# A change to a kernel

A Trainium2 kernel in Tile for eight cores. Each change is traced through the code before it is run; then its result is given, and at the end why.

## The inputs

From the reference program:

~~~python
D_MODEL = 1024
BATCH = 1
SEQ = 512
DEPTH = 1
PLE_DIM = 256
EPS = 1e-6
SSD_HEADDIM = 64
SSD_INNER = D_MODEL
SSD_HEADS = SSD_INNER // SSD_HEADDIM
SSD_GROUPS = 2
SSD_STATE = 128
SSD_CONV = 4
SSD_CHUNK = 128
SSD_CONV_CH = SSD_INNER + 2 * SSD_GROUPS * SSD_STATE
CONF_CH = D_MODEL
CONF_KERNEL = 31
OFF_XBC = SSD_INNER
OFF_DT = OFF_XBC + SSD_CONV_CH
OFF_GLU = OFF_DT + SSD_HEADS
OFF_GATE = OFF_GLU + 2 * CONF_CH
N_IN = OFF_GATE + 2 * D_MODEL
N_GROUPS = 4
EXPERTS_PER_GROUP = 8
N_EXPERTS = N_GROUPS * EXPERTS_PER_GROUP
TOP_K = 2
D_EXPERT = 512
MOE_BLOCK = 256
kernel_name = 'hybrid_ssd_conformer_hmoe_block'
~~~

The reference program's inputs, by name, type and shape, before any split over the cores:

~~~text
x: bfloat16 [1, 512, 1024]
p: bfloat16 [1, 1, 512, 256]
norm_mix_g: bfloat16 [1, 1024]
w_in: bfloat16 [1, 1024, 6672]
ssd_conv_w: bfloat16 [1, 4, 1536]
ssd_conv_b: bfloat16 [1, 1536]
ssd_dt_bias: bfloat16 [1, 16]
ssd_a_log: bfloat16 [1, 16]
ssd_d: bfloat16 [1, 16]
ssd_norm_g: bfloat16 [1, 1024]
w_ssd_out: bfloat16 [1, 1024, 1024]
conf_dw_w: bfloat16 [1, 31, 1024]
conf_dw_b: bfloat16 [1, 1024]
conf_ln_g: bfloat16 [1, 1024]
conf_ln_b: bfloat16 [1, 1024]
w_conf_out: bfloat16 [1, 1024, 1024]
w_o: bfloat16 [1, 1024, 1024]
norm_ffn_g: bfloat16 [1, 1024]
router_group_w: bfloat16 [1, 1024, 4]
router_group_b: bfloat16 [1, 4]
router_expert_w: bfloat16 [1, 1024, 32]
router_expert_b: bfloat16 [1, 32]
expert_w_gate: bfloat16 [1, 32, 1024, 512]
expert_w_up: bfloat16 [1, 32, 1024, 512]
expert_w_down: bfloat16 [1, 32, 512, 1024]
norm_ple_g: bfloat16 [1, 1024]
w_ple_gate: bfloat16 [1, 1024, 1024]
w_ple_proj: bfloat16 [1, 256, 1024]
final_norm_g: bfloat16 [1024]
~~~

## The kernel

This version passes the check below.

~~~python
from contextlib import ExitStack
import numpy as np
import concourse.bass as bass
from concourse import mybir
BF = mybir.dt.bfloat16
F16 = mybir.dt.float16
F32 = mybir.dt.float32
I32 = mybir.dt.int32
U32 = mybir.dt.uint32
AF = mybir.ActivationFunctionType
OP = mybir.AluOpType
AX = mybir.AxisListType
SH = ("core_a", "core_b", "hbm")
EPS = 1e-6
CAP = 96
SX = 2.0 ** -6
SC = 2.0 ** -4
SY = 2.0 ** -8
NE = 4
NTH = -(-512 // CAP) - 1
NPE, NDV, NPO = 18, 10, 3
def input_shard_spec():
    return {
        "p": (None, None, SH, None),
        "expert_w_gate": (None, SH, None, None),
        "expert_w_up": (None, SH, None, None),
        "expert_w_down": (None, SH, None, None),
    }
def kernel(tc, ins, outs):
    nc = tc.nc
    V, A, P, T, S = nc.vector, nc.scalar, nc.gpsimd, nc.tensor, nc.sync
    GR = [list(range(8))]
    with ExitStack() as es:
        sb = es.enter_context(tc.sbuf_pool(name="sb", bufs=1))
        ps = es.enter_context(tc.psum_pool(name="ps", bufs=1))
        cur = [0]
        SZ = {BF: 2, F16: 2, F32: 4, I32: 4, U32: 4}
        def al(name, shape, dt, at=None):
            n = SZ[dt]
            for s in shape[1:]:
                n *= s
            n = (n + 31) // 32 * 32
            if at is None:
                off = cur[0]
                cur[0] += n
            else:
                off = at[0]
                at[0] += n
            return sb.tile(shape, dt, name=name, offset=off)
        def acc(name="acc"):
            return ps.tile([128, 512], F32, name=name, tag="acc", bufs=4)
        def tpt(dt, name="tp"):
            return ps.tile([128, 1024], dt, name=name, tag="tp", bufs=2)
        def smt(name="sm"):
            return ps.tile([128, 512], F32, name=name, tag="sm", bufs=2)
        recvG = al("recvG", [128, 8, 2, 64], F16)
        recvC = al("recvC", [128, 8, 64], F16)
        recvY = al("recvY", [128, 8, 64], F16)
        sendG = al("sendG", [128, 8, 2, 64], F16)
        sendC = al("sendC", [128, 8, 64], F16)
        sendY = al("sendY", [128, 8, 64], F16)
        assert cur[0] == 8192
        U = al("U", [128, 4, 1024], F16)
        UG = al("UG", [128, 4, 32], F16)
        recvM = al("recvM", [128, 4, 8, 2, 64], F16)
        ms_at = cur[0]
        msend = al("msend", [128, 4, 8, 2, 64], F16)
        gsrc = al("gsrc", [64, 32], F16)
        us_at = cur[0]
        usrc = al("usrc", [64, 1024], F16)
        fsrc = al("fsrc", [64, 1024], BF)
        idb = al("idb", [128, 128], BF)
        idh = al("idh", [128, 128], F16)
        id32 = al("id32", [128, 128], F32)
        tri32 = al("tri32", [128, 128], F32)
        trib = al("trib", [128, 128], BF)
        on32 = al("on32", [128, 128], F32)
        onb = al("onb", [128, 128], BF)
        onm = al("onm", [128, 128], BF)
        half = al("half", [128, 64], F32)
        iotac = al("iotac", [128, CAP], F16)
        iotaci = al("iotaci", [128, CAP], I32)
        iota32 = al("iota32", [64, 32], F32)
        iota32i = al("iota32i", [64, 32], I32)
        epc = al("epc", [128, 2], F32)
        vrow = al("vrow", [8, 128], BF)
        vrow2 = al("vrow2", [48, 128], BF)
        vecs = al("vecs", [128, 56], F32)
        crow = al("crow", [32, 128], BF)
        crow2 = al("crow2", [15, 128], BF)
        cvec = al("cvec", [128, 32], F32)
        svec = al("svec", [128, 15], F32)
        gexp = al("gexp", [128, 6, 8, 64], BF)
        dtb = al("dtb", [128, 2], BF)
        alog = al("alog", [128, 2], BF)
        dsk = al("dsk", [128, 1], BF)
        rbias = al("rbias", [64, 40], BF)
        wrb = al("wrb", [128, 8, 40], BF)
        wr = al("wr", [128, 8, 40], F32)
        xo_at = cur[0]
        xown = al("xown", [64, 1024], BF)
        xTo = al("xTo", [128, 8, 64], BF)
        pown = al("pown", [64, 256], BF)
        pT = al("pT", [128, 2, 64], BF)
        re0 = cur[0]
        wexp = [(al("wg0", [128, 8, 512], BF), al("wu0", [128, 8, 512], BF), al("wd0", [128, 4, 1024], BF))]
        rx = [cur[0]]
        wso = al("wso", [128, 8, 1024], BF)
        wco = al("wco", [128, 8, 1024], BF)
        woo = al("woo", [128, 8, 1024], BF)
        ry = [cur[0]]
        wple_at = [rx[0] + 24576]
        xta = [al(f"xt{t}", [128, 2, 1024], BF) for t in range(2)]
        xt = [xta[t // 2][:, t % 2, :] for t in range(4)]
        NW = ["ga", "gb", "xs", "B", "C", "z", "g1", "g2"]
        win = {n: al("w_" + n, [128, 8, 128], BF) for n in NW}
        wdt = al("wdt", [128, 8, 2], BF)
        uT = [al(f"uT{k}", [128, 512], F16) for k in range(8)]
        dgc = al("dgc", [128, NPE, 128], BF)
        dgs = al("dgs", [128, 12, 128], BF)
        gpad = al("gpad", [128, 544], F16)
        xpad = [al(f"xpad{i}", [128, 520], F16) for i in range(3)]
        thg = al("thg", [128, 512], F32)
        xbc = [al(f"xbc{i}", [128, 512], F16) for i in range(3)]
        sz = al("sz", [128, 512], F32)
        jnk = al("jnk", [128, 1024], BF, at=[cur[0]])
        jnk2 = al("jnk2", [128, 1024], BF, at=[cur[0] + 2048])
        E = al("E", [128, 4, 2, 128], F16)
        Ea = al("Ea", [128, 3, 2, 128], F16)
        sgm = al("sgm", [128, 8, 128], F32)
        dth = al("dth", [128, 8], BF)
        dtl = al("dtl", [128, 8], BF)
        cvd = al("cvd", [128, 512], F32)
        cvp = al("cvp", [128, 512], F32)
        ptm = al("ptm", [128, 512], F32)
        acol = al("acol", [128, 8], F32)
        cbm = al("cbm", [128, 4, 128], F16)
        dgh = al("dgh", [128, 4, 128], BF, at=[cur[0]])
        dgl = al("dgl", [128, 4, 128], BF, at=[cur[0] + 1024])
        Mm = al("Mm", [128, 4, 2, 128], F16)
        Ct = al("Ct", [128, 3, 2, 128], F16)
        xdt = al("xdt", [128, 4, 2, 64], F16)
        xde = al("xde", [128, 4, 2, 64], F16)
        Bt = al("Bt", [128, 4, 128], F16)
        prevs = al("prevs", [128, 3, 128], F16)
        wsrc = al("wsrc", [128, 512], BF)
        stf = al("stf", [128, 3, 128], F32)
        dtp = al("dtp", [128, 4, 2], F32)
        dtn = al("dtn", [128, 4, 2], F32)
        dtv = al("dtv", [128, 4, 2], F32)
        dtsc = al("dtsc", [128, 4, 2], F32)
        dskf = al("dskf", [128, 1], F32)
        trs = al("trs", [128, 128], F32)
        dta = al("dta", [128, 4, 2], F32)
        ea = al("ea", [128, 2], F32)
        cdec = al("cdec", [128, 4, 2], F32)
        ss = al("ss", [128, 4], F32)
        rst = al("rst", [128, 4], F32)
        ytmp = al("ytmp", [128, 512], F32)
        cvh = al("cvh", [128, 31], F32)
        end_y = cur[0]
        with tc.collective(
            replica_groups=GR,
            shared_outs=[recvG[:], recvY[:], recvC[:], U[:], UG[:], recvM[:]],
            sems=9,
        ) as cc:
            sG, sY, sU, sC, sH, *sM = cc.sems
            V.memset(onb[:], 1.0)
            V.memset(on32[:], 1.0)
            V.memset(half[:], -0.5)
            V.memset(wsrc[:], 0.0)
            P.memset(epc[:, 0:1], EPS)
            P.memset(epc[:, 1:2], EPS * SY * SY)
            def sel(out, src, pat, op, base, cm):
                P.affine_select(out=out[:], in_=src[:], pattern=pat, compare_op=op, fill=0.0, base=base, channel_multiplier=cm)
            sel(idb, onb, [[1, 128]], OP.is_equal, 0, -1)
            sel(id32, on32, [[1, 128]], OP.is_equal, 0, -1)
            sel(tri32, on32, [[1, 128]], OP.is_ge, 0, -1)
            sel(trib, onb, [[1, 128]], OP.is_ge, 0, -1)
            P.iota(iotaci[:], pattern=[[1, CAP]], base=1, channel_multiplier=0)
            P.iota(iota32i[:], pattern=[[1, 32]], base=0, channel_multiplier=0)
            P.memset(wrb[:, :, 4:8], 0.0)
            P.memset(rbias[:, 4:8], -1e30)
            P.memset(gpad[:, 0:30], 0.0)
            for i in range(3):
                P.memset(xpad[i][:, 0:3], 0.0)
            xin = ins["x"][0]
            D = S.dma_start
            D(out=vrow[0:8, :], in_=ins["norm_mix_g"][0].rearrange("(c p) -> c p", p=128))
            for t in range(4):
                D(out=xt[t], in_=xin[t * 128:(t + 1) * 128, :])
            pid = S.partition_id()
            grp = pid // 4
            w = ins["w_in"][0].rearrange("(k p) n -> p k n", p=128)
            col = {
                "z": pid * 128, "xs": pid * 128 + 1024, "B": grp * 128 + 2048, "C": grp * 128 + 2304,
                "ga": pid * 128 + 2576, "gb": pid * 128 + 3600, "g1": pid * 128 + 4624, "g2": pid * 128 + 5648,
            }
            coff = [pid * 128, grp * 128 + 1024, grp * 128 + 1280]
            bulk = []
            def chain(d, depth):
                if len(bulk) >= depth:
                    tc.add_manual_dep(d.ins, bulk[-depth].ins.name, mybir.DependencyInfo(mybir.DependencyClass.Sync, mybir.DependencyReason.DATA), reason="throttle")
                bulk.append(d)
            def ld(out, in_):
                chain(S.dma_start(out=out, in_=in_), 3)
            def lw(n):
                chain(D(out=win[n][:], in_=w[:, :, bass.ds(col[n], 128)]), 4)
            def lcw(i):
                D(out=crow2[4 * i:4 * i + 4, :], in_=ins["ssd_conv_w"][0][:, bass.ds(coff[i], 128)])
            def lcb(i):
                D(out=crow2[12 + i:13 + i, :], in_=ins["ssd_conv_b"][0:1, bass.ds(coff[i], 128)])
            lw("xs")
            D(out=crow[0:31, :], in_=ins["conf_dw_w"][0][:, bass.ds(pid * 128, 128)])
            lw("B")
            D(out=wdt[:], in_=w[:, :, bass.ds(pid * 2 + 2560, 2)])
            D(out=crow[31:32, :], in_=ins["conf_dw_b"][0:1, bass.ds(pid * 128, 128)])
            lw("gb")
            D(out=dtb[:], in_=ins["ssd_dt_bias"][0:1, bass.ds(pid * 2, 2)].to_broadcast([128, 2]))
            lcw(0)
            lcw(1)
            lw("ga")
            D(out=alog[:], in_=ins["ssd_a_log"][0:1, bass.ds(pid * 2, 2)].to_broadcast([128, 2]))
            lcw(2)
            lcb(0)
            lw("C")
            lcb(1)
            lcb(2)
            for h in range(2):
                D(out=dsk[h * 64:(h + 1) * 64, :], in_=ins["ssd_d"][0:1, bass.ds(pid * 2 + h, 1)].to_broadcast([64, 1]))
            lw("z")
            D(out=xown[:], in_=xin[bass.ds(pid * 64, 64), :])
            D(out=pown[:], in_=ins["p"][0, 0])
            lw("g1")
            for i, n in enumerate(["ssd_norm_g", "conf_ln_g", "conf_ln_b"]):
                D(out=vrow2[i * 8:(i + 1) * 8, :], in_=ins[n][0].rearrange("(c p) -> c p", p=128))
            lw("g2")
            for i, n in enumerate(["norm_ffn_g", "norm_ple_g"]):
                D(out=vrow2[24 + i * 8:32 + i * 8, :], in_=ins[n][0].rearrange("(c p) -> c p", p=128))
            D(out=vrow2[40:48, :], in_=ins["final_norm_g"].rearrange("(c p) -> c p", p=128))
            small = [
                (rbias[:, 0:4], ins["router_group_b"][0:1, :].to_broadcast([64, 4])),
                (rbias[:, 8:40], ins["router_expert_b"][0:1, :].to_broadcast([64, 32])),
            ]
            def kv(ap):
                return ap.rearrange("(k p) n -> p k n", p=128)
            for wt, n in [(wco, "w_conf_out"), (wso, "w_ssd_out"), (woo, "w_o")]:
                for hh in range(8):
                    ld(wt[:, hh:hh + 1, :], kv(ins[n][0])[:, hh:hh + 1, :])
                    if small and hh % 2:
                        o_, i_ = small.pop(0)
                        D(out=o_, in_=i_)
            ld(wrb[:, :, 0:4], kv(ins["router_group_w"][0]))
            ld(wrb[:, :, 8:40], kv(ins["router_expert_w"][0]))
            def lexp(e, tl):
                for tt, n, kk in zip(tl, ["expert_w_gate", "expert_w_up", "expert_w_down"], [8, 8, 4]):
                    src = kv(ins[n][0, e])
                    for hh in range(4):
                        sl = slice(hh * kk // 4, (hh + 1) * kk // 4)
                        ld(tt[:, sl, :], src[:, sl, :])
            lexp(0, wexp[0])
            def after(b, a):
                tc.add_manual_dep(b.ins, a.ins.name, mybir.DependencyInfo(mybir.DependencyClass.Sync, mybir.DependencyReason.DATA), reason="order")
            def pw_half(out, in_):
                return P.tensor_tensor(out, in_, half[0:in_.shape[0], 0:in_.shape[1]], OP.pow)
            wsrc_ = [wsrc[:]]
            wu_ = acc("wu")
            def warm(n):
                for i in range(n):
                    T.matmul(wu_[:], lhsT=idb[:], rhs=wsrc_[0], start=True, stop=True)
            warm(11)
            pwi = []
            for t in range(4):
                if t % 2 == 0:
                    A.activation(jnk[:], xt[t], AF.Square, scale=1.0 / 32.0, accum_out=ss[:, t:t + 1])
                else:
                    V.scalar_tensor_tensor(jnk2[:], xt[t], 1.0 / 1024.0, xt[t], OP.mult, OP.mult, accum_out=ss[:, t:t + 1])
                if t % 2:
                    sl = slice(t - 1, t + 1)
                    ad = P.tensor_scalar(ss[:, sl], ss[:, sl], EPS, None, OP.add)
                    if pwi:
                        after(ad, pwi[0])
                    pwi.append(pw_half(rst[:, sl], ss[:, sl]))
                    for tt in (t - 1, t):
                        V.tensor_scalar(dgh[:, tt, :], id32[:], rst[:, tt:tt + 1], None, OP.mult)
                        V.scalar_tensor_tensor(dgl[:, tt, :], id32[:], rst[:, tt:tt + 1], dgh[:, tt, :], OP.mult, OP.subtract)
            pv = acc("pv")
            pvb = pv[:].bitcast(BF)
            T.transpose(pvb[:, 0:8], vrow[:], idb[0:8, 0:8])
            A.copy(vecs[:, 0:8], pvb[:, 0:8])
            warm(2)
            for k in range(8):
                tp = ps.tile([128, 512], F32, name="uf", tag=("tp", "sm")[k % 2], bufs=2)
                for t in range(4):
                    o = tp[:, t * 128:(t + 1) * 128]
                    T.matmul(o, lhsT=xt[t][:, k * 128:(k + 1) * 128], rhs=dgh[:, t, :], start=True, stop=False)
                    T.matmul(o, lhsT=xt[t][:, k * 128:(k + 1) * 128], rhs=dgl[:, t, :], start=False, stop=True)
                if k % 2:
                    V.tensor_scalar(uT[k][:], tp[:], vecs[:, k:k + 1], None, OP.mult)
                else:
                    A.activation(uT[k][:], tp[:], AF.Copy, scale=vecs[:, k:k + 1])
            V.memset(onm[:], 1.0 / 1024.0)
            P.tensor_copy(idh[:], id32[:])
            P.tensor_scalar(trs[:], tri32[:], SC, None, OP.mult)
            P.tensor_copy(iotac[:], iotaci[:])
            P.tensor_copy(iota32[:], iota32i[:])
            pc = smt()
            pcb = pc[:].bitcast(BF)
            T.transpose(pcb[:, 0:32], crow[:], idb[0:32, 0:32])
            A.copy(cvec[:], pcb[:, 0:32])
            A.activation(cvh[:], cvec[:, 0:31], AF.Copy, scale=0.5)
            A.activation(ea[:], alog[:], AF.Exp)
            for k in range(NPE):
                A.activation(dgc[:, k, :], idb[:], AF.Copy, scale=cvh[:, k:k + 1])
            pc2 = smt()
            pcb2 = pc2[:].bitcast(BF)
            T.transpose(pcb2[:, 0:15], crow2[:], idb[0:15, 0:15])
            V.tensor_copy(svec[:], pcb2[:, 0:15])
            for k in range(12):
                V.tensor_scalar(dgs[:, k, :], idb[:], svec[:, k:k + 1], None, OP.mult)
            def proj(names, dep=None):
                o = {n: acc() for n in names}
                for k in range(8):
                    for n in names:
                        mi = T.matmul(o[n][:], lhsT=win[n][:, k, :], rhs=uT[k][:], start=(k == 0), stop=(k == 7))
                        if dep is not None:
                            after(mi, dep)
                            dep = None
                return o
            o1 = proj(["xs", "B"])
            dps = smt()
            for t in range(4):
                for k in range(8):
                    T.matmul(dps[:, t * 2:t * 2 + 2], lhsT=uT[k][:, t * 128:(t + 1) * 128], rhs=wdt[:, k, :], start=(k == 0), stop=(k == 7))
            A.copy(xpad[0][:, 3:515], o1["xs"][:])
            V.tensor_copy(xpad[1][:, 3:515], o1["B"][:])
            V.tensor_tensor(dtp[:], dps[:, 0:8].rearrange("p (c h) -> p c h", h=2), dtb[:].unsqueeze(1).to_broadcast([128, 4, 2]), OP.add)
            A.activation(dtv[:], dtp[:], AF.Softplus)
            V.scalar_tensor_tensor(dta[:], dtv[:], -1.0, ea[:].unsqueeze(1).to_broadcast([128, 4, 2]), OP.mult, OP.mult)
            V.tensor_scalar(dtsc[:], dtv[:], SX, None, OP.mult)
            V.tensor_scalar(dskf[:], dsk[:], SX * SC, None, OP.mult)
            o2 = proj(["gb", "ga"])
            A.activation(thg[:], o2["gb"][:], AF.Tanh, scale=0.5)
            V.scalar_tensor_tensor(gpad[:, 30:542], thg[:], 1.0, o2["ga"][:], OP.add, OP.mult)
            o3 = proj(["C"])
            V.tensor_copy(xpad[2][:, 3:515], o3["C"][:])
            def tap(eng, dst, k, first):
                if first:
                    eng.tensor_scalar(dst[:], gpad[:, k:k + 512], cvh[:, k:k + 1], None, OP.mult)
                elif eng is V:
                    eng.scalar_tensor_tensor(dst[:], gpad[:, k:k + 512], cvh[:, k:k + 1], dst[:], OP.mult, OP.add)
                else:
                    eng.tensor_scalar(ptm[:], gpad[:, k:k + 512], cvh[:, k:k + 1], None, OP.mult)
                    eng.tensor_tensor(dst[:], dst[:], ptm[:], OP.add)
            for k in range(NPE + NDV, 31):
                tap(P, cvp, k, k == NPE + NDV)
            dfl = dta[:].rearrange("p c h -> p (c h)")
            V.tensor_copy(dth[:], dfl)
            V.tensor_tensor(dtl[:], dfl, dth[:], OP.subtract)
            sp = smt()
            T.matmul(sp[:, 0:8], lhsT=trib[:], rhs=dth[:], start=True, stop=False)
            T.matmul(sp[:, 0:8], lhsT=trib[:], rhs=dtl[:], start=False, stop=True)
            V.tensor_copy(acol[:], sp[:, 0:8])
            for cp in range(2):
                sg = acc("acs")
                for j in range(4):
                    for part in (dth, dtl):
                        T.matmul(sg[:, j * 128:(j + 1) * 128], lhsT=part[:, cp * 4 + j:cp * 4 + j + 1].to_broadcast([128, 128]), rhs=trib[:], start=(part is dth), stop=(part is dtl))
                for j in range(4):
                    V.tensor_scalar(sgm[:, cp * 4 + j, :], sg[:, j * 128:(j + 1) * 128], acol[:, cp * 4 + j:cp * 4 + j + 1], 0.0, OP.subtract, OP.min)
                last_exp = A.activation(E[:, cp * 2:cp * 2 + 2, :, :], sgm[:, cp * 4:cp * 4 + 4].rearrange("p (c h) l -> p c h l", h=2), AF.Exp)
                sv = sg[:].rearrange("p (c h l) -> p c h l", c=2, h=2)
                A.activation(cdec[:, cp * 2:cp * 2 + 2].unsqueeze(3), sv[:, :, :, 127:128], AF.Exp)
                if cp == 0:
                    A.activation(Ea[:, 0], sv[:, 1], AF.Exp)
                else:
                    last_exp = A.activation(Ea[:, 1:3], sv, AF.Exp)
            for i in range(3):
                cv = acc("cv")
                for k in range(4):
                    T.matmul(cv[:], lhsT=dgs[:, i * 4 + k, :], rhs=xpad[i][:, k:k + 512], start=(k == 0), stop=(k == 3))
                sil = A.activation(xbc[i][:], cv[:], AF.Silu, bias=svec[:, 12 + i:13 + i])
                after(sil, last_exp)
            o4 = proj(["z"])
            after(A.activation(sz[:], o4["z"][:], AF.Silu), last_exp)
            cvc = acc("cvc")
            def conv(lo, hi):
                for k in range(lo, hi):
                    T.matmul(cvc[:], lhsT=dgc[:, k, :], rhs=gpad[:, k:k + 512], start=(k == 0), stop=(k == NPE - 1))
            def gate(i, n, dep=None):
                og = proj([n], dep)[n]
                A.activation(sendG[:, :, i, :], og[:].rearrange("p (s t) -> p s t", s=8), AF.Tanh, scale=0.5)
            conv(0, NPE // 2)
            xsT, BT, CT = xbc
            tx = tpt(F16)
            for c in range(4):
                T.transpose(tx[:, c * 128:(c + 1) * 128], xsT[:, c * 128:(c + 1) * 128], idh[:])
            V.tensor_tensor(
                xdt[:].rearrange("p c h q -> p (c h) q"), tx[:, 0:512].rearrange("p (j q) -> p j q", q=64),
                dtsc[:].rearrange("p c h -> p (c h)").unsqueeze(2).to_broadcast([128, 8, 64]), OP.mult)
            V.tensor_tensor(
                xde[:].rearrange("p c h q -> p (c h) q"), xdt[:].rearrange("p c h q -> p (c h) q"),
                E[:, :, :, 127:128].rearrange("p c h o -> p (c h) o").to_broadcast([128, 8, 64]), OP.mult)
            tb = tpt(F16)
            for c in range(3):
                T.transpose(tb[:, c * 128:(c + 1) * 128], BT[:, c * 128:(c + 1) * 128], idh[:])
            A.copy(Bt[:, 0:3, :], tb[:, 0:384].rearrange("p (c n) -> p c n", c=3))
            cb = acc("cb")
            for c in range(4):
                T.matmul(cb[:, c * 128:(c + 1) * 128], lhsT=BT[:, c * 128:(c + 1) * 128], rhs=CT[:, c * 128:(c + 1) * 128], start=True, stop=True)
            V.tensor_tensor(cbm[:], cb[:].rearrange("p (c l) -> p c l", c=4), trs[:].unsqueeze(1).to_broadcast([128, 4, 128]), OP.mult)
            for h in range(2):
                V.tensor_tensor(Mm[:, :, h, :], E[:, :, h, :], cbm[:], OP.mult)
                V.scalar_tensor_tensor(Ct[:, :, h, :], Ea[:, :, h, :], SC, CT[:, 128:512].rearrange("p (c l) -> p c l", c=3), OP.mult, OP.mult)
            pv2_ = tpt(BF)
            T.transpose(pv2_[:, 0:48], vrow2[:], idb[0:48, 0:48])
            A.copy(vecs[:, 8:56], pv2_[:, 0:48])
            for i, r in enumerate([1, 4, 5, 6, 2, 3]):
                P.tensor_copy(gexp[:, i], vecs[:, r * 8:r * 8 + 8].unsqueeze(2).to_broadcast([128, 8, 64]))
            tpx = tpt(BF)
            for k in range(8):
                T.transpose(tpx[:, k * 64:(k + 1) * 64], xown[:, k * 128:(k + 1) * 128], idb[0:64, 0:64])
            A.copy(xTo[:].rearrange("p c t -> p (c t)"), tpx[:, 0:512])
            tpp = tpt(BF)
            for k in range(2):
                T.transpose(tpp[:, k * 64:(k + 1) * 64], pown[:, k * 128:(k + 1) * 128], idb[0:64, 0:64])
            A.copy(pT[:].rearrange("p c t -> p (c t)"), tpp[:, 0:128])
            P.tensor_copy(wr[:], wrb[:])
            conv(NPE // 2, NPE)
            for k in range(NPE, NPE + NDV):
                tap(V, cvd, k, k == NPE)
            V.tensor_tensor(cvd[:], cvd[:], cvp[:], OP.add)
            V.scalar_tensor_tensor(sendC[:].rearrange("p s t -> p (s t)"), cvc[:], cvec[:, 31:32], cvd[:], OP.add, OP.add)
            inc = cc.remote_dma_broadcast_einops(recvC[:], sendC[:], remote_sem=sC, rearrange="R p S f -> S p R f")
            cc.wait_inc(sC, inc, acquire=[recvC[:]])
            st = smt()
            for c in range(3):
                T.matmul(st[:, c * 128:(c + 1) * 128], lhsT=Bt[:, c, :], rhs=xde[:, c].rearrange("p h q -> p (h q)"), start=True, stop=True)
            V.tensor_copy(stf[:, 0, :], st[:, 0:128])
            for c in range(1, 3):
                for h in range(2):
                    hs = slice(h * 64, h * 64 + 64)
                    V.scalar_tensor_tensor(stf[:, c, hs], stf[:, c - 1, hs], cdec[:, c, h:h + 1], st[:, c * 128 + h * 64:c * 128 + h * 64 + 64], OP.mult, OP.add)
            V.tensor_copy(prevs[:], stf[:])
            yp = acc("yp")
            for c in range(4):
                for h in range(2):
                    o = yp[h * 64:(h + 1) * 64, c * 128:(c + 1) * 128]
                    T.matmul(o, lhsT=xdt[:, c, h, :], rhs=Mm[:, c, h, :], start=True, stop=(c == 0))
                    if c:
                        T.matmul(o, lhsT=prevs[:, c - 1, h * 64:(h + 1) * 64], rhs=Ct[:, c - 1, h, :], start=False, stop=True)
            V.scalar_tensor_tensor(ytmp[:], xsT[:], dskf[:, 0:1], yp[:], OP.mult, OP.add)
            V.scalar_tensor_tensor(sendY[:].rearrange("p s t -> p (s t)"), ytmp[:], SY / (SX * SC), sz[:], OP.mult, OP.mult)
            inc = cc.remote_dma_broadcast_einops(recvY[:], sendY[:], remote_sem=sY, rearrange="R p S f -> S p R f")
            cc.wait_inc(sY, inc, acquire=[recvY[:]])
            gate(0, "g1")
            yy = [ry[0]]
            F = lambda n, dt=F32, shape=None: al(n, shape or [128, 8, 64], dt, at=yy)
            xc = F("xc"); xg = F("xg"); xc2 = F("xc2", BF); tln = F("tln"); cact = F("cact", F16)
            ysq = F("ysq", BF); yg = F("yg", F16)
            gs1 = F("gs1"); m1 = F("m1"); m2 = F("m2"); mix = F("mix", F16)
            assert yy[0] - ry[0] <= 20480 + 512
            yy = [ry[0]]
            hg = F("hg"); hg16 = F("hg16", F16); hsq = F("hsq", BF)
            yy = [ry[0]]
            xe = F("xe", F16, [128, 8, NE, CAP]); Sel = F("Sel", F16, [128, 4, NE, CAP]); SelT = F("SelT", F16, [CAP, NE, 512])
            hgt = F("hgt", F16, [128, 4, CAP]); hdn = F("hdn", BF, [128, 4, CAP])
            hgt2 = F("hgt2", F16, [128, 4, CAP]); hdn2 = F("hdn2", BF, [128, 4, CAP])
            yex = [F(f"yex{e}", F16, [CAP, 1024]) for e in range(NE)]
            e1_at = yy[0]
            yy = [ry[0]]
            h2 = F("h2"); h2g = F("h2g", BF); h2s = F("h2s", BF); pv2 = F("pv2", F32, [64, 1]); pr2 = F("pr2", F32, [64, 1]); pd = F("pd", F32, [64, 64]); pbs = F("pbs", F32, [128, 64])
            lg2 = F("lg2"); tg2 = F("tg2"); h3 = F("h3"); h3g = F("h3g", BF); h3s = F("h3s", BF)
            rt3 = F("rt3", F32, [64, 1]); rr3 = F("rr3", F32, [64, 1])
            assert yy[0] <= e1_at
            yy = [e1_at]
            for e in (1, 2):
                wexp.append((F(f"wg{e}", BF, [128, 8, 512]), F(f"wu{e}", BF, [128, 8, 512]), F(f"wd{e}", BF, [128, 4, 1024])))
                lexp(e, wexp[e])
                if e == 1:
                    late = len(bulk) - 2
            hT = F("hT")
            lnv = F("lnv", F32, [64, 1]); lnr = F("lnr", F32, [64, 1]); lnd = F("lnd", F32, [64, 64])
            yv = F("yv", F32, [64, 1]); yr = F("yr", F32, [64, 1]); yd = F("yd", F32, [64, 64])
            G4h = F("G4h", F16, [128, 4, 4]); msk = F("msk", BF, [128, 4, 4]); posh = F("posh", F16, [128, 4, 4]); wc = F("wc", F32, [CAP, 4])
            cntf = F("cntf", F32, [128, 1 + NTH]); thr = F("thr", F32, [128, NTH]); cnti = F("cnti", I32, [128, 4])
            rt = F("rt", F32, [64, 1]); rr = F("rr", F32, [64, 1]); lgt = F("lgt", F32, [64, 40])
            gm8 = F("gm8", F32, [64, 8]); gi8 = F("gi8", U32, [64, 8]); gif = F("gif", F32, [64, 8])
            em = F("em", F32, [64, 32]); gmask = F("gmask", F32, [64, 4]); e8 = F("e8", F32, [64, 8]); ei8 = F("ei8", U32, [64, 8]); eif = F("eif", F32, [64, 8])
            gth = F("gth", F32, [64, 4]); gnum = F("gnum", F32, [64, 4]); gden = F("gden", F32, [64, 4]); gs = F("gs", F32, [64, 1]); gp = F("gp", F32, [64, 2])
            vd = F("vd", F32, [64, 1]); vt = F("vt", F32, [64, 1]); gB = F("gB", F32, [64, 32]); gA = F("gA", F32, [64, 32])
            rbf = F("rbf", F32, [64, 40])
            pw = al("pw", [128, 512], F32, at=[xo_at])
            SelT2 = al("SelT2", [CAP, NE, 512], F16, at=[us_at])
            ms_ = [ms_at]
            yex2 = [al(f"yo{e}", [CAP, 1024], F16, at=ms_) for e in range(NE)]
            ovf = al("ovf", [128, 8, 512], F16, at=[0])
            for i in range(NTH):
                P.memset(thr[:, i:i + 1], float(CAP * (i + 1)))
            print("SBUF", ry[0], e1_at, end_y, yy[0])
            H2 = [slice(0, 4), slice(4, 8)]
            def rstd_col(sq, eps, v, r, name, dep=None):
                t = smt(name)
                for k in range(8):
                    ri = T.matmul(t[0:64, 0:1], lhsT=sq[:, k, :], rhs=onm[:, 0:1], start=(k == 0), stop=(k == 7))
                    if dep is not None:
                        after(ri, dep)
                        dep = None
                A.activation(v[:], t[0:64, 0:1], AF.Identity, bias=epc[0:64, eps:eps + 1])
                pw_half(r[:], v[:])
            def bc_row(r, dg, name):
                V.tensor_scalar(dg[:], id32[0:64, 0:64], r[:, 0:1], None, OP.mult)
                b = smt(name + "b")
                T.matmul(b[:, 0:64], lhsT=on32[0:64, :], rhs=dg[:], start=True, stop=True)
                return b[:, 0:64]
            def rstd_row(sq, eps, v, r, dg, name, dep=None):
                rstd_col(sq, eps, v, r, name, dep)
                return bc_row(r, dg, name)
            def bc(ap, n):
                return ap.unsqueeze(1).to_broadcast([128, n, 64])
            mn = smt("mn")
            for k in range(8):
                mni = T.matmul(mn[:, 0:64], lhsT=onm[:], rhs=recvC[:, k, :], start=(k == 0), stop=(k == 7))
            for q in H2:
                V.tensor_tensor(xc[:, q], recvC[:, q], bc(mn[:, 0:64], 4), OP.subtract)
                A.activation(xc2[:, q], xc[:, q], AF.Square)
            V.tensor_tensor(xg[:], xc[:], gexp[:, 4], OP.mult)
            rstd_col(xc2, 0, lnv, lnr, "ln")
            gate(1, "g2", mni)
            inc = cc.remote_dma_broadcast_einops(recvG[:], sendG[:], remote_sem=sG, rearrange="R p S g f -> S p R g f")
            cc.wait_inc(sG, inc, acquire=[recvG[:]])
            lnb = bc_row(lnr, lnd, "ln")
            ygi = V.tensor_tensor(yg[:], recvY[:], gexp[:, 0], OP.mult)
            A.activation(ysq[:], recvY[:], AF.Square)
            rstd_col(ysq, 1, yv, yr, "yss")
            for q in H2:
                after(V.tensor_tensor(tln[:, q], xg[:, q], bc(lnb, 4), OP.mult), ygi)
                V.tensor_tensor(tln[:, q], tln[:, q], gexp[:, 5, q], OP.add)
                A.activation(cact[:, q], tln[:, q], AF.Silu)
            def mm64(wt, rhs, name, nk=8):
                o = []
                for hf in range(2):
                    t = acc(name)
                    for d in range(4):
                        for k in range(nk):
                            T.matmul(t[:, d * 64:(d + 1) * 64], lhsT=wt[:, k, (hf * 4 + d) * 128:(hf * 4 + d + 1) * 128], rhs=rhs[:, k, :], start=(k == 0), stop=(k == nk - 1))
                    o.append(t[:, 0:256].rearrange("p (c t) -> p c t", c=4))
                return o
            ys = mm64(wso, yg, "ys")
            yb = bc_row(yr, yd, "yss")
            V.scalar_tensor_tensor(gs1[:], recvG[:, :, 0, :], 1.0, bc(yb, 8), OP.add, OP.mult)
            yc = mm64(wco, cact, "yc")
            for i, q in enumerate(H2):
                V.tensor_tensor(m1[:, q], ys[i], gs1[:, q], OP.mult)
            for i, q in enumerate(H2):
                V.scalar_tensor_tensor(m2[:, q], recvG[:, q, 1, :], 1.0, yc[i], OP.add, OP.mult)
                V.tensor_tensor(mix[:, q], m1[:, q], m2[:, q], OP.add)
            ho = mm64(woo, mix, "ho")
            for i, q in enumerate(H2):
                V.scalar_tensor_tensor(hT[:, q], ho[i], 0.5, xTo[:, q], OP.mult, OP.add)
                V.tensor_tensor(hg[:, q], hT[:, q], gexp[:, 1, q], OP.mult)
                A.activation(hsq[:, q], hT[:, q], AF.Square)
                A.copy(hg16[:, q], hg[:, q])
            rxx = [rx[0]]
            wexp.append((al("wg3", [128, 8, 512], BF, at=rxx), al("wu3", [128, 8, 512], BF, at=rxx), al("wd3", [128, 4, 1024], BF, at=rxx)))
            wpl = al("wpl", [128, 8, 1024], BF, at=rxx)
            wpp = al("wpp", [128, 2, 1024], BF, at=rxx)
            rstd_col(hsq, 0, rt, rr, "tl")
            P.tensor_copy(rbf[:], rbias[:])
            tl2 = smt("tl2")
            for k in range(8):
                T.matmul(tl2[0:64, 0:40], lhsT=hg[:, k, :], rhs=wr[:, k, :], start=(k == 0), stop=(k == 7))
            V.scalar_tensor_tensor(lgt[:], tl2[0:64, 0:40], rr[:, 0:1], rbf[:], OP.mult, OP.add)
            tu = tpt(F16, "tu")
            for k in range(8):
                T.transpose(tu[0:64, k * 128:(k + 1) * 128], hg16[:, k, :], idh[:])
            A.activation(usrc[:], tu[0:64, :], AF.Copy, scale=rr[:, 0:1])
            inc = cc.remote_dma_broadcast_einops(U[:], usrc[:], remote_sem=sU, repeat="R (a p) f -> S (R p) a f", sizes={"p": 16})
            cc.wait_inc(sU, inc, acquire=[U[:]])
            V.max(gm8[:], lgt[:, 0:8])
            V.max_index(gi8[:], gm8[:], lgt[:, 0:8])
            V.tensor_copy(gif[:], gi8[:])
            V.tensor_scalar(gmask[:], iota32[:, 0:4], gif[:, 0:1], -1e30, OP.not_equal, OP.mult)
            V.tensor_tensor(em[:].rearrange("p (g e) -> p g e", g=4), lgt[:, 8:40].rearrange("p (g e) -> p g e", g=4), gmask[:].unsqueeze(2).to_broadcast([64, 4, 8]), OP.add)
            V.max(e8[:], em[:])
            V.tensor_tensor(vd[:], e8[:, 0:1], e8[:, 1:2], OP.subtract)
            V.max_index(ei8[:], e8[:], em[:])
            V.tensor_copy(eif[:], ei8[:])
            P.tensor_scalar(gth[:], lgt[:, 0:4], gm8[:, 0:1], None, OP.subtract)
            A.activation(gth[:], gth[:], AF.Tanh, scale=0.5)
            P.tensor_scalar(gnum[:], gth[:], 1.0, None, OP.add)
            P.tensor_scalar(gden[:], gth[:], -1.0, 1.0, OP.mult, OP.add)
            V.reciprocal(gden[:], gden[:])
            P.tensor_tensor(gnum[:], gnum[:], gden[:], OP.mult)
            P.tensor_tensor(gnum[:, 0:2], gnum[:, 0:2], gnum[:, 2:4], OP.add)
            P.tensor_tensor(gs[:], gnum[:, 0:1], gnum[:, 1:2], OP.add)
            A.activation(vt[:], vd[:], AF.Tanh, scale=-0.5)
            V.tensor_scalar(gA[:], iota32[:], eif[:, 0:1], None, OP.is_equal)
            V.scalar_tensor_tensor(gB[:], iota32[:], eif[:, 1:2], gA[:], OP.is_equal, OP.add)
            gai = V.scalar_tensor_tensor(gA[:], iota32[:], eif[:, 1:2], gA[:], OP.is_equal, OP.subtract)
            after(V.reciprocal(gp[:, 0:1], gs[:]), gai)
            V.scalar_tensor_tensor(gA[:], gA[:], vt[:, 0:1], gB[:], OP.mult, OP.add)
            V.tensor_scalar(gsrc[:], gA[:], gp[:, 0:1], 0.5, OP.mult, OP.mult)
            inc = cc.remote_dma_broadcast_einops(UG[:], gsrc[:], remote_sem=sH, repeat="R (a p) f -> S (R p) a f", sizes={"p": 16})
            cc.wait_inc(sH, inc, acquire=[UG[:]])
            wu_ = acc("wu")
            wsrc_[0] = wexp[0][0][:, 0, :]
            warm(14)
            pidv = V.partition_id()
            ug4 = UG[:, :, bass.ds(pidv * 4, 4)]
            mski = V.tensor_scalar(msk[:], ug4, 0.0, None, OP.is_gt)
            V.tensor_copy(G4h[:], ug4)
            pp = smt("pp")
            for a in range(4):
                T.matmul(pp[:, a * 4:a * 4 + 4], lhsT=trib[:], rhs=msk[:, a, :], start=True, stop=(a == 0))
                for b in range(a):
                    T.matmul(pp[:, a * 4:a * 4 + 4], lhsT=onb[:], rhs=msk[:, b, :], start=False, stop=(b == a - 1))
            for b in range(4):
                T.matmul(pp[:, 16:20], lhsT=onb[:], rhs=msk[:, b, :], start=(b == 0), stop=(b == 3))
            V.tensor_tensor(posh[:].rearrange("p a e -> p (a e)"), pp[:, 0:16], msk[:].rearrange("p a e -> p (a e)"), OP.mult)
            lexp(3, wexp[3])
            ld(wpp[:], kv(ins["w_ple_proj"][0]))
            for hh in range(8):
                ld(wpl[:, hh:hh + 1, :], kv(ins["w_ple_gate"][0])[:, hh:hh + 1, :])
            for d in bulk[late:late + 3]:
                after(d, mski)
            V.reduce_max(cntf[:, 0:1], pp[:, 16:20], axis=AX.X)
            V.tensor_tensor(cntf[:, 1:1 + NTH], thr[:], cntf[:, 0:1].to_broadcast([128, NTH]), OP.is_lt)
            V.reduce_sum(cntf[:, 0:1], cntf[:, 1:1 + NTH], axis=AX.X)
            V.tensor_copy(cnti[:, 0:1], cntf[:, 0:1])
            after(P.memset(ovf[:], 0.0), mski)
            def moe_round(SelT, yex):
                for a in range(4):
                    V.tensor_tensor(Sel[:, a], iotac[:].unsqueeze(1).to_broadcast([128, NE, CAP]), posh[:, a, :].unsqueeze(2).to_broadcast([128, NE, CAP]), OP.is_equal)
                for dh in range(2):
                    os_ = [acc("xe") for d in range(4)]
                    for a in range(4):
                        for d in range(4):
                            T.matmul(os_[d][:, 0:NE * CAP], lhsT=U[:, a, (dh * 4 + d) * 128:(dh * 4 + d + 1) * 128], rhs=Sel[:, a].rearrange("p e c -> p (e c)"), start=(a == 0), stop=(a == 3))
                    for d in range(4):
                        f = xe[:, dh * 4 + d].rearrange("p e c -> p (e c)")
                        if d % 2:
                            V.tensor_copy(f, os_[d][:, 0:NE * CAP])
                        else:
                            A.copy(f, os_[d][:, 0:NE * CAP])
                for e in range(NE):
                    tS = tpt(F16, "tS")
                    for a in range(4):
                        T.transpose(tS[0:CAP, a * 128:(a + 1) * 128], Sel[:, a, e, :], idh[:])
                    V.tensor_copy(SelT[:, e].rearrange("c (r a u) -> c a r u", r=8, a=4), tS[0:CAP, 0:512].rearrange("c (a r u) -> c a r u", a=4, r=8))
                wps = smt("wps")
                for e in range(NE):
                    for a in range(4):
                        T.matmul(wps[0:CAP, e:e + 1], lhsT=Sel[:, a, e, :], rhs=G4h[:, a, e:e + 1], start=(a == 0), stop=(a == 3))
                V.tensor_copy(wc[:], wps[0:CAP, 0:4])
                def gate_up(e):
                    wg, wu, wd = wexp[e]
                    og, ou = acc("og"), acc("ou")
                    for f in range(4):
                        for k in range(8):
                            T.matmul(og[:, f * CAP:(f + 1) * CAP], lhsT=wg[:, k, f * 128:(f + 1) * 128], rhs=xe[:, k, e, :], start=(k == 0), stop=(k == 7))
                    for f in range(4):
                        for k in range(8):
                            T.matmul(ou[:, f * CAP:(f + 1) * CAP], lhsT=wu[:, k, f * 128:(f + 1) * 128], rhs=xe[:, k, e, :], start=(k == 0), stop=(k == 7))
                    sg_, hd_ = (hgt, hdn) if e % 2 == 0 else (hgt2, hdn2)
                    A.activation(sg_[:].rearrange("p f c -> p (f c)"), og[:, 0:4 * CAP], AF.Silu)
                    V.tensor_tensor(hd_[:].rearrange("p f c -> p (f c)"), ou[:, 0:4 * CAP], sg_[:].rearrange("p f c -> p (f c)"), OP.mult)
                def down(e):
                    wd = wexp[e][2]
                    hd_ = hdn if e % 2 == 0 else hdn2
                    for hh in range(2):
                        oy = acc("oy")
                        for f in range(4):
                            T.matmul(oy[0:CAP, :], lhsT=hd_[:, f, :], rhs=wd[:, f, hh * 512:(hh + 1) * 512], start=(f == 0), stop=(f == 3))
                        if hh:
                            V.tensor_scalar(yex[e][:, hh * 512:(hh + 1) * 512], oy[0:CAP, :], wc[:, e:e + 1], None, OP.mult)
                        else:
                            A.activation(yex[e][:, hh * 512:(hh + 1) * 512], oy[0:CAP, :], AF.Copy, scale=wc[:, e:e + 1])
                gate_up(0)
                for e in range(1, NE):
                    gate_up(e)
                    down(e - 1)
                down(NE - 1)
            def combine(SelT, yex, d):
                o = acc("cmb")
                for e in range(NE):
                    T.matmul(o[:], lhsT=yex[e][:, d * 128:(d + 1) * 128], rhs=SelT[:, e, :], start=(e == 0), stop=(e == NE - 1))
                return o
            moe_round(SelT, yex)
            nr = nc.values_load(cnti[0:1, 0:1], min_val=0, max_val=NTH)
            with tc.If(nr > 0):
                with tc.For_i(0, nr, 1) as i:
                    V.tensor_scalar(posh[:], posh[:], -float(CAP), None, OP.add)
                    moe_round(SelT2, yex2)
                    for d in range(8):
                        o = combine(SelT2, yex2, d)
                        V.tensor_tensor(ovf[:, d], o[:], ovf[:, d], OP.add)
            for d in range(8):
                o = combine(SelT, yex, d)
                p = d // 2
                V.tensor_tensor(msend[:, p, :, d % 2, :], o[:].rearrange("q (r f) -> q r f", r=8), ovf[:, d].rearrange("q (r f) -> q r f", r=8), OP.add)
                if d % 2:
                    inc = cc.remote_dma_broadcast_einops(recvM[:, p], msend[:, p], remote_sem=sM[p], rearrange="R p S c f -> S p R c f")
                    cc.wait_inc(sM[p], inc, acquire=[recvM[:, p]])
            pps = acc("pps")
            for d in range(8):
                for k in range(2):
                    T.matmul(pps[:, d * 64:(d + 1) * 64], lhsT=wpp[:, k, d * 128:(d + 1) * 128], rhs=pT[:, k, :], start=(k == 0), stop=(k == 1))
            A.activation(pw[:], pps[:], AF.Copy, scale=0.5)
            wu_ = acc("wu")
            warm(4)
        fin = al("fin", [64, 8, 1024], BF, at=[re0])
        with tc.collective(replica_groups=GR, shared_outs=[fin[:]], sems=1) as cc:
            (sF,) = cc.sems
            mo = []
            for hf in range(2):
                mt = acc("mo")
                mo.append(mt[:, 0:256].rearrange("p (c t) -> p c t", c=4))
                for p in range(2):
                    for r in range(8):
                        lmo = T.matmul(mt[:, p * 128:(p + 1) * 128], lhsT=idh[:], rhs=recvM[:, hf * 2 + p, r].rearrange("p c f -> p (c f)"), start=(r == 0), stop=(r == 7))
            for q in H2:
                V.tensor_tensor(h2[:, q], mo[q.start // 4], hT[:, q], OP.add)
                V.tensor_tensor(h2g[:, q], h2[:, q], gexp[:, 2, q], OP.mult)
                A.activation(h2s[:, q], h2[:, q], AF.Square)
            pb = rstd_row(h2s, 0, pv2, pr2, pd, "sp2", lmo)
            V.tensor_copy(pbs[:], pb)
            pg = mm64(wpl, h2g, "pg")
            pwv = pw[:].rearrange("p (c t) -> p c t", c=8)
            for i, q in enumerate(H2):
                V.tensor_tensor(lg2[:, q], pg[i], bc(pbs[:], 4), OP.mult)
                A.activation(tg2[:, q], lg2[:, q], AF.Tanh, scale=0.5)
                V.scalar_tensor_tensor(tg2[:, q], tg2[:, q], 1.0, pwv[:, q], OP.add, OP.mult)
                V.tensor_tensor(h3[:, q], tg2[:, q], h2[:, q], OP.add)
                A.activation(h3s[:, q], h3[:, q], AF.Square)
                (V if i else P).tensor_tensor(h3g[:, q], h3[:, q], gexp[:, 3, q], OP.mult)
            rstd_col(h3s, 0, rt3, rr3, "s3")
            tf = [tpt(BF, "tf") for i in range(2)]
            for k in range(8):
                T.transpose(tf[k // 4][0:64, (k % 4) * 128:(k % 4 + 1) * 128], h3g[:, k, :], idb[:])
            V.tensor_scalar(fsrc[:, 0:512], tf[0][0:64, 0:512], rr3[:, 0:1], None, OP.mult)
            A.activation(fsrc[:, 512:1024], tf[1][0:64, 0:512], AF.Copy, scale=rr3[:, 0:1])
            inc = cc.remote_dma_broadcast_einops(fin[:], fsrc[:], remote_sem=sF, repeat="R p f -> S p R f")
            cc.wait_inc(sF, inc, acquire=[fin[:]])
        if True:
            S.dma_start(out=outs[0][0].rearrange("(r p) f -> p r f", p=64), in_=fin[:])
~~~

## The check

Each version is built for the chip and then run in the instruction-level simulator with its race detector on. The run must end, and the outputs must be finite and agree with the reference within bounds. A version can fail by a data race, a semaphore race, a deadlock, NaN or inf, wrong values, a read of memory that it has not written, or a refusal by the build. The simulator fills memory that was never written with NaN and refuses most reads of bytes that still belong to an earlier tile. Tile gives a tile its slot at its first write; tiles of one tag take their slots in the order in which the code first writes them, while other ready work may be reordered; a deadlock over slots is found when the kernel is built.

## Change 1, to the kernel above

~~~diff
--- before.py
+++ after.py
@@ -2,6 +2,8 @@
 import numpy as np
 import concourse.bass as bass
 from concourse import mybir
+from concourse.libnrt import ArmIdentity
+from concourse.replica_groups import get_dma_mask_from_physical
 BF = mybir.dt.bfloat16
 F16 = mybir.dt.float16
 F32 = mybir.dt.float32
@@ -17,6 +19,7 @@
 SC = 2.0 ** -4
 SY = 2.0 ** -8
 NE = 4
+ARMS = 512
 NTH = -(-512 // CAP) - 1
 NPE, NDV, NPO = 18, 10, 3
 def input_shard_spec():
@@ -710,6 +713,7 @@
             wu_ = acc("wu")
             warm(4)
         fin = al("fin", [64, 8, 1024], BF, at=[re0])
+        ids = [ArmIdentity(k, n=ARMS) for k in range(ARMS)]
         with tc.collective(replica_groups=GR, shared_outs=[fin[:]], sems=1) as cc:
             (sF,) = cc.sems
             mo = []
@@ -740,7 +744,12 @@
                 T.transpose(tf[k // 4][0:64, (k % 4) * 128:(k % 4 + 1) * 128], h3g[:, k, :], idb[:])
             V.tensor_scalar(fsrc[:, 0:512], tf[0][0:64, 0:512], rr3[:, 0:1], None, OP.mult)
             A.activation(fsrc[:, 512:1024], tf[1][0:64, 0:512], AF.Copy, scale=rr3[:, 0:1])
-            inc = cc.remote_dma_broadcast_einops(fin[:], fsrc[:], remote_sem=sF, repeat="R p f -> S p R f")
-            cc.wait_inc(sF, inc, acquire=[fin[:]])
-        if True:
-            S.dma_start(out=outs[0][0].rearrange("(r p) f -> p r f", p=64), in_=fin[:])
+            for arm in tc.SwitchCoreId([mybir.EngineType.Pool, mybir.EngineType.SP], n=ARMS):
+                rank = arm.logical % 8
+                chip = {a.logical: a.pa for a in ids if a // 128 == arm // 128}
+                root = chip[arm.logical - rank]
+                masks = [get_dma_mask_from_physical(chip[arm.logical - rank + r].phys, root.phys) for r in range(8)]
+                cc.remote_dma(fin[:, rank, :], fsrc[:], remote_sem=sF, pid=root.pnc, routing_id=root.rid, dma_engine_mask=masks[rank])
+                if rank == 0:
+                    cc.wait_inc(sF, sum(bin(m).count("1") for m in masks), acquire=[fin[:]])
+                    S.dma_start(out=outs[0][0].rearrange("(r p) f -> p r f", p=64), in_=fin[:])
~~~

### Trace

1. The hunks, in order.
- Imports: `ArmIdentity` and `get_dma_mask_from_physical` are added. No buffer is touched.
- Constant: `ARMS = 512`.
- Before the second collective: `ids = [ArmIdentity(k, n=ARMS) for k in range(ARMS)]`, a Python list only.
- Tail: the broadcast of `fsrc` into every core's `fin`, its `wait_inc` on `sF`, and the store to `outs[0]` go. In their place stands a switch over 512 arms on Pool and SP. Each arm sends `fsrc` into slot `rank` of one root's `fin`. The arm with `rank == 0` waits on `sF` and stores. No PSUM bank, pool tag or tile size changes.

2. Arm arithmetic. `rank = arm.logical % 8`.
- Logical id 0: rank 0, root key 0 - 0 = 0.
- Logical id 5: rank 5, root key 0.
- A middle arm, with logical id 261: 261 % 8 = 5, root key 256.
- Logical id 511: rank 7, root key 504.

The dictionary `chip` keeps the identities with the same `// 128`, a block of 128 cores, which is the 16 chips times 8 cores of a node. Does the key always lie in the dictionary? 128 is a multiple of 8, so if logical ids stay inside their block of 128, the group of eight from root to root + 7 lies inside it too. For logical id 261 the keys are 256 to 263, all in block 2. Nothing printed contradicts that condition. The definition of `ArmIdentity` is not printed, so its `//`, `.logical` and `.pa` are taken as used.

3. Shapes of the send. `fin` is `[64, 8, 1024]` BF, so `fin[:, rank, :]` is `[64, 1024]` BF, and `fsrc` is `[64, 1024]` BF. Both have 64 partitions and 2048 bytes per partition, with a contiguous inner run and no cast. Ranks 0 to 7 write bytes 0–2047, 2048–4095, up to 14336–16383 of each partition of the root's `fin`. Do two senders overlap? No: the eight runs are disjoint and together fill all 16384 bytes. The index order (partition, sender, feature) equals what `"R p f -> S p R f"` gave, so the store's `"(r p) f -> p r f"` still places sender r's tokens at rows 64r to 64r+63.

4. Who writes `fsrc` before the send? Two instructions: `V.tensor_scalar(fsrc[:, 0:512], ...)` and `A.activation(fsrc[:, 512:1024], ...)`. Together they cover all 1024 columns on 64 partitions. The send names `fsrc[:]`, so the tile tracker sees both as producers across engines and Pool must wait for both. Both stand outside the switch and before it, so no arm can run without them.

5. Semaphore count at the root. `masks` holds eight entries, one per sender r, each from `chip[root + r].phys` and `root.phys`. Sender r uses `masks[rank]` from its own arm, and the root sums the set bits of all eight. Is the same list formed in sender and root? In both it depends only on `chip` and the root id, so the entries are identical. If, for illustration, the masks have 16 bits each, the wait is for 128; if sender 3 had 8 bits, both sides would use 8. The Trainium skill's page on DMA engines says that each participating engine's last descriptor adds one, after that engine's data, and that only the full count means all landed. The wait is for the sum over all senders, so no subset meets it, and surplus increments do not appear. Whether `remote_dma` adds exactly one per mask bit is in a helper that is not printed; the call passes the mask explicitly and the sum uses it, which is consistent.

6. Can the wait be met by another operation's increments? `sF` is the only semaphore of this collective, and the only sends that name it are these. There is one wait, on the root. On ranks 1 to 7 nothing increments `sF` and nothing waits on it. No core is left waiting for a count that never comes; the root includes its own send, since the arm issues `remote_dma` before testing `rank == 0`.

7. Landing zone. `fin` is at `re0`, on top of `wg0` (8192 bytes) and `wu0` (8192 bytes), total 16384. Could a fast peer write the root's `fin` while the root still reads `wg0`? Readers are `gate_up(0)`, the overflow loop and `warm(4)`, whose `wsrc_[0]` is `wexp[0][0][:, 0, :]`. All stand before `tc.collective(..., shared_outs=[fin[:]])`, which still declares the buffer, so the collective's ready signalling covers it; a remote write goes through that same `cc` object. A fast sender must therefore hold until the root has released those bytes. Each arm names `fin` and `fsrc`, as the old call did.

8. The store. `S.dma_start(...)` reads all of `fin` on SP, behind `wait_inc` with `acquire=[fin[:]]`, inside the arm of the root. Pool and SP are both in the switch's engine list, so the send and the store have engines that follow the branch. No V, A or T instruction is in an arm. All 16384 bytes per partition are written before the read: no NaN is read there.

9. Ranks 1 to 7 no longer write `outs[0]`. Is that a fault? Before, all eight cores wrote the same whole tensor, as `xin` and the output are addressed in full on each core. If the output of each core were inspected, seven would be unwritten. The lines that choose which core's output is compared are not printed. The result is a replicated whole, so one core's copy holds everything; nothing shown demands the other seven.

10. DMA hazards: there is no crossbar transpose in the kernel, so the hang that the Trainium skill's page on debugging hangs describes for transposes beside remote writes does not arise. PSUM and space are unchanged.

11. Weighing. The riskiest new access is the root's read of `fin` after eight independent sends; it closes with `cc.wait_inc(sF, sum(...), acquire=[fin[:]])`, a full count from an identical mask list. Left open are the unprinted builder names and whether seven unwritten outputs matter; the latter would show as NaN. The printed lines contain no race or hang, so the forecast is a pass, with moderate confidence.

Verdict before the run: it passes the check (chance of passing: 66 in 100).

### Result

The version passed the check.

## Why change 1 passed

A near version read memory that it had not written, or went out of bounds:

~~~text
concourse.bass_interp.WorkerFailure: Worker process crashed during simulation: 2 (exit code 1), 3 (exit code 1), 5 (exit code 1), 7 (exit code 1)
Worker 2 raised RuntimeError: Attempt to read data for sbuf tensor fin_2246 (id: 213) accessed memory that's potentially conflicting with
- wg0_145 (line 52, id: 51)
- wu0_146 (line 52, id: 52)
~~~

From that version to this one:

~~~diff
--- before.py
+++ after.py
@@ -745,5 +745,5 @@
             V.tensor_scalar(fsrc[:, 0:512], tf[0][0:64, 0:512], rr3[:, 0:1], None, OP.mult)
             A.activation(fsrc[:, 512:1024], tf[1][0:64, 0:512], AF.Copy, scale=rr3[:, 0:1])
-            for arm in tc.SwitchCoreId([mybir.EngineType.Pool], n=ARMS):
+            for arm in tc.SwitchCoreId([mybir.EngineType.Pool, mybir.EngineType.SP], n=ARMS):
                 rank = arm.logical % 8
                 chip = {a.logical: a.pa for a in ids if a // 128 == arm // 128}
@@ -753,4 +753,3 @@
                 if rank == 0:
                     cc.wait_inc(sF, sum(bin(m).count("1") for m in masks), acquire=[fin[:]])
-        if True:
-            S.dma_start(out=outs[0][0].rearrange("(r p) f -> p r f", p=64), in_=fin[:])
+                    S.dma_start(out=outs[0][0].rearrange("(r p) f -> p r f", p=64), in_=fin[:])
~~~

The change leaves only the arm with `rank == 0` with a landed `fin`. That arm calls `cc.wait_inc(sF, sum(bin(m).count("1") for m in masks), acquire=[fin[:]])`. By default this call executes nothing itself and only declares the count that `sF` will gain. It makes that core's later accesses of `fin` wait for the count.

The easiest place to break is the store, because the other ranks have no data in `fin`. Eight senders fill slots 0 to 7 of the root's buffer only; on ranks 1 to 7, `fin` at `re0` still lies over `wg0` and `wu0`.

The near version kept `S.dma_start(... in_=fin[:])` after the switch, so every core ran it. Worker 2 was refused for reading `fin_2246` where `wg0_145` and `wu0_146` were, and workers 3, 5 and 7 crashed too. Even a padded count after the join brings no bytes to those cores.

The passing version puts the store under `if rank == 0:` inside the arm and adds `mybir.EngineType.SP` to the switch, so SP takes the branch. Only the root reads `fin`, and the sum over all eight masks orders that read after all eight slices. The deciding rule is the check's refusal of bytes still belonging to an earlier tile, shown by the message.

On a chip. No chip run of this version is shown, and a pass in the simulator leaves that open.

The trace in hindsight. Step 8 decided it: the store sits in the root's arm, behind the acquire and with SP in the engine list.

Step 7's list of readers is incomplete: `warm(14)` also reads `wg0`, because `wsrc_[0] = wexp[0][0][:, 0, :]` stands just before it. It too stands before the second `tc.collective(...)`, so the step's conclusion holds.

Step 6 is false where it says that on ranks 1 to 7 nothing increments `sF` and nothing waits on it. The join of the switch pads the arms that announce less up to the largest count, and every announced count is waited for at the end of the kernel. Those cores are not left hanging because of that padding.

Step 9's doubt is settled by the pass: the check did not need output from ranks 1 to 7. Steps 2, 5 and 7 rested on unprinted helpers: `ArmIdentity`, one increment per mask bit, and the ready signalling.

To carry over. When an all-to-all broadcast becomes a gather to one core, check that every read of the landing buffer runs only on the receiving core, and that the engine issuing it is in the switch's list.
